# A change to a kernel

A Trainium2 kernel in raw Bass. Each change is traced through the code before it is run; then its result is given, and at the end why.

## The inputs

From the reference program:

~~~python
D_MODEL = 1024
BATCH = 1
SEQ = 256
DEPTH = 1
MEM_LEN = 256
EPS = 1e-6
SSD_HEADS = 16
SSD_HEAD_DIM = 64
SSD_WIDTH = SSD_HEADS * SSD_HEAD_DIM
SSD_GROUPS = 4
SSD_STATE = 128
CONV_WIDTH = 4
SSD_CHUNK = 128
CONV_CH = SSD_WIDTH + 2 * SSD_GROUPS * SSD_STATE
DA_HEADS = 8
DA_HEAD_DIM = 64
DA_V_DIM = 2 * DA_HEAD_DIM
DA_WIDTH = DA_HEADS * DA_V_DIM
Q_BLOCK = 128
NUM_BUCKETS = 32
MAX_DISTANCE = 128
IN_SIZES = (SSD_WIDTH, CONV_CH, SSD_HEADS, DA_WIDTH, DA_WIDTH, DA_WIDTH)
IN_WIDTH = SSD_WIDTH + CONV_CH + SSD_HEADS + 3 * DA_WIDTH
MIX_WIDTH = SSD_WIDTH + DA_WIDTH
CROSS_HEADS = 4
CROSS_HEAD_DIM = D_MODEL // CROSS_HEADS
D_FF = 2816
DEPTH_2 = 2
N_MIXERS = 4
N_MEM = 256
NEG = -1e30
D_FF_2 = ((8 * D_MODEL // 3 + 255) // 256) * 256
POOL_WINDOWS = (2, 4, 8, 16)
POOL_GROUP = D_MODEL // len(POOL_WINDOWS)
NSA_HEADS = 16
NSA_KV_HEADS = 4
NSA_HEAD_DIM = D_MODEL // NSA_HEADS
NSA_CMP_BLOCK = 32
NSA_CMP_STRIDE = 16
NSA_SEL_BLOCK = 64
NSA_N_SELECT = 16
def setup_inputs(seed=0):
    out = dict(first_inputs(seed))
    for name, value in second_inputs(seed + 1).items():
        if name != "x":
            out[name + "_2"] = value
    return out
def setup_inputs(seed=0):
    import zlib
    import numpy as np
    out = dict(_drawn_inputs(seed))
    spreads = {}
    factors = {'norm_ffn1_w': 4.556,
     'conv_b': 6.933,
     'd_skip': 6.235,
     'ssd_norm_w': 4.716,
     'lambda_k1': 3.31,
     'lambda_k2': 2.981,
     'subln_w': 6.307,
     'norm_cross_w': 8.0,
     'norm_mem_w': 8.0,
     'norm_ffn2_w': 8.0,
     'ffn1_norm_2': 5.314,
     'mix_norm_2': 3.936,
     'xattn_norm_2': 8.0,
     'mem_norm_2': 8.0,
     'ffn2_norm_2': 6.51,
     'pool_b_2': 3.233,
     'nsa_cmp_pos_2': 2.759,
     'final_norm_2': 2.806}
    for name, (base, spread) in spreads.items():
        noise = np.random.default_rng([zlib.crc32(name.encode()), seed]).standard_normal(out[name].shape)
        drawn = base * np.exp(spread * noise) if base else spread * noise
        out[name] = __import__('jax').numpy.asarray(drawn.astype(out[name].dtype))
    for name, factor in factors.items():
        out[name] = (out[name] * factor).astype(out[name].dtype)
    return out
~~~

## The kernel

This version passes the check below. Parts that the changes do not touch are left out, as marked.

~~~python
from contextlib import ExitStack
import math
import numpy as np
import concourse.bass as bass
from concourse import mybir
F32 = mybir.dt.float32
F32R = mybir.dt.float32r
BF16 = mybir.dt.bfloat16
ALU = mybir.AluOpType
ACT = mybir.ActivationFunctionType
AX_X = mybir.AxisListType.X
P = 128
S = 256
D = 1024
TT = S // P
KC = D // P
F = 2816
FI = F // 256
EPS = 1e-6
NEG = -1e30
RAW = 3
SPL = 3
SSD_HEADS, SSD_P, SSD_GROUPS, CONV_W = 16, 64, 4, 4
DA_HEADS, DA_DIM = 8, 64
BUCKETS, MAX_DIST = 32, 128
X_HEADS, X_DIM = 4, 256
NSA_HEADS, NSA_KV, NSA_DIM = 16, 4, 64
# ... lines 28 to 32 left out
STAGES = ["ffn", "mixer", "cross", "ffn",
          "ffn", "pool", "cross", "ffn",
# ... lines 35 to 40 stand in the diff
def _cols():
    at = 0
# ... lines 43 to 51 left out
K_IDENT, K_TRIU, K_SEGMASK, K_CAUSAL, K_CMPMASK, K_ANYVIS, K_ONES, K_FLIP, K_PAIR, K_INVCNT, NCONST = 0, 128, 256, 384, 640, 672, 674, 802, 930, 932, 996
# ... lines 53 to 55 left out
A_Z, A_XS, A_BT, A_CT, A_BTOK, A_XP, A_CV, A_XST, A_XDT = 2048, 4096, 6144, 7168, 8192, 8704, 9740, 10764, 11788
A_Q, A_K, A_V, A_BIAS, A_S, A_WT, A_MEM = 2048, 4096, 6144, 8192, 10240, 11264, 11776
A_YTMP = A_BTOK
# ... lines 59 to 64 stand in the diff
A_GATE, A_HID, A_DTW = 2048, 3072, 4096
ARENA = 13920
class Position:
    def __init__(self):
        self.tile = 0
        self.ffn = 0
        self.norm = 0
        self.split = 0
        self.chunks = 0
        self.stat = 0
        self.mem = 0
        self.rstd = 0
        self.sum = 0
        self.turn = 0
# ... lines 79 to 84 stand in the diff
    ctx = ExitStack()
    with ctx:
        def sb(name, shape, dt=F32):
            return ctx.enter_context(nc.sbuf_tensor(name, shape, dt))
        def sem(name):
            return ctx.enter_context(nc.semaphore(name))
# ... lines 91 to 96 left out
        mT_hi = sb("mT_hi", [P, KC, S], F32R)
        mT_lo = sb("mT_lo", [P, KC, S], F32R)
        h_hi = sb("h_hi", [P, 2, 2, S], F32R)
        h_lo = sb("h_lo", [P, 2, 2, S], F32R)
# ... lines 101 to 108 stand in the diff
        zeros = sb("zeros", [P, 512], BF16)
        ident16 = sb("ident16", [P, P], BF16)
# ... lines 111 to 113 left out
        minus_half = sb("minus_half", [P, 16])
# ... lines 115 to 117 left out
        arena = sb("arena", [P, ARENA])
        PS = ctx.enter_context(nc.psum_tensor("PS", [P, 8, 512], F32))
# ... lines 120 to 127 left out
                return v.rearrange("p (a b c) -> p a b c", a=shape[0], b=shape[1])
            return v
# ... lines 130 to 137 stand in the diff
        ident = con[:, K_IDENT:K_IDENT + P]
        nmax = small[:, 0:8].rearrange("p (a b) -> p a b", a=2)
        esum = small[:, 8:16].rearrange("p (a b) -> p a b", a=2)
        rsum = small[:, 16:24].rearrange("p (a b) -> p a b", a=2)
# ... lines 142 to 150 left out
        def heads(v, n, w):
            return v.unsqueeze(2).broadcast_to([P, n, w])
        def blk_parts(i):
            return [m[:, 4 * i:4 * i + 4, :].rearrange("p a b -> p (a b)")[:, 0:960] for m in (mT_hi, mT_lo)]
        def column(name, c=0, n=1):
            at = COLS[name][0] + c
            return col[:, at:at + n]
# ... lines 158 to 174 left out
        mhi_ready = sem("mhi_ready")
        mlo_ready = sem("mlo_ready")
# ... lines 177 to 185 left out
        rrow_ready = sem("rrow_ready")
        chunk_done = sem("chunk_done")
# ... lines 188 to 193 stand in the diff
        window_ready = sem("window_ready")
        setup_small = sem("setup_small")
        dtw_hi_ready = sem("dtw_hi_ready")
        dtw_ready = sem("dtw_ready")
        landed = [sem(f"landed{i}") for i in range(RAW)]
        hi_ready = sem("hi_ready")
        lo_ready = sem("lo_ready")
        tile_used = sem("tile_used")
# ... lines 202 to 216 left out
        tlo_ready = sem("tlo_ready")
# ... lines 218 to 243 left out
        tab_landed = sem("tab_landed")
# ... lines 245 to 273 left out
        logits_done = sem("logits_done")
        max_ready = sem("max_ready")
        exp_done = sem("exp_done")
        prob_ready = sem("prob_ready")
        prob_turned = sem("prob_turned")
        probT_ready = sem("probT_ready")
        pv_done = sem("pv_done")
        o_ready = sem("o_ready")
# ... lines 282 to 308 left out
        def _(pool):
# ... lines 310 to 318 left out
            def chain(instruction):
                steps[0] += 1
                instruction.then_inc(pool_step, 1)
                pool.wait_ge(pool_step, steps[0])
# ... lines 323 to 330 left out
            def statistic(dst, double=False):
# ... lines 332 to 344 left out
                if not double:
                    pool.tensor_tensor(dst, var, minus_half[:, 0:2], ALU.pow).then_inc(rcol_ready, 1)
                else:
                    chain(pool.tensor_tensor(r1, var, minus_half[:, 0:2], ALU.pow))
                    chain(pool.tensor_tensor(r2, r1, r1, ALU.mult))
                    chain(pool.tensor_tensor(r2, r2, var2, ALU.mult))
                    chain(pool.tensor_scalar(r2, r2, EPS, None, ALU.add))
# ... lines 352 to 366 stand in the diff
                    pool.dma_start(toep, tab[0:DA_HEADS, 1, :]).then_inc(tab_stored, 16)
                    xp, cv = area(A_XP, 2, 2, S + 3), area(A_CV, 2, 2, S)
                    for j in range(8):
                        pool.wait_ge(bank_free[j % 4], j // 4 + 2)
# ... lines 371 to 385 left out
                        pool.tensor_tensor(o, o, t[:, 0, :], ALU.add).then_inc(conv_pool_done, 1)
# ... lines 387 to 389 left out
                                   bass.AP(tensor=toep.tensor, offset=0, ap=[[1, P], [384, DA_HEADS], [1, S]])
                                   ).then_inc(bias_landed, 16)
# ... lines 392 to 399 stand in the diff
                elif stage == "nsa":
# ... lines 401 to 404 left out
        def _(pe):
# ... lines 406 to 410 left out
            def banks_free():
                for b in range(4):
                    if (n := (at.proj - b + 3) // 4) > 0:
                        pe.wait_ge(bank_free[b], n)
            def next_proj(src, rows_out, fresh=None, mid=None):
                if at.proj >= 4:
                    pe.wait_ge(bank_free[at.proj % 4], at.proj // 4)
                proj(at.tile, at.tile % SPL, 4 + at.proj % 4, src, rows_out, fresh, mid)
                at.tile += 1
                at.proj += 1
            def next_accumulate(hi, lo, k0, start, stop):
                accumulate(at.tile, at.tile % SPL, hi[:, k0:k0 + 2, :], lo[:, k0:k0 + 2, :], start, stop)
                at.tile += 1
            def statistic_sums(double=False):
                pe.wait_ge(acc_ready, at.stat + 1)
                for j in range(4 if double else 2):
                    last = pe.matmul(PS[:, 0, j:j + 1], acc[:, j // 2, (j % 2) * P:(j % 2 + 1) * P],
                                     con[:, K_ONES:K_ONES + 1], start=True, stop=True, skip_group_check=True)
                last.then_inc(sum_done, 1)
            def statistic_row(double=False):
                pe.wait_ge(diag_ready, at.stat + 1)
                for j in range(2 if double else 1):
                    last = pe.matmul(PS[:, 1, j * S:(j + 1) * S], con[:, K_ONES:K_ONES + P], diag[:, j, :],
                                     start=True, stop=True, skip_group_check=True)
                last.then_inc(row_done, 1)
                at.stat += 1
# ... lines 437 to 470 left out
            def turn(src, ready=None, base=0):
# ... lines 472 to 484 left out
                at.turn += 1
# ... lines 486 to 494 stand in the diff
                proj(n0, n0 % SPL, 4, "x", False, at.norm - 1)
                statistic_sums(double)
                proj(n0 + 1, (n0 + 1) % SPL, 5, "x", False, None, lambda: statistic_row(double))
                pe.wait_ge(rrow_ready, at.stat)
# ... lines 499 to 570 stand in the diff
                for d in range(KC):
                    for c in range(2):
                        k = d - d % 2 + c
                        w = k * 256 + (d % 2) * P
                        if d % 2 == 0:
                            pe.wait_ge(xlo_ready, KC * (at.norm - 1) + k + 1)
# ... lines 577 to 872 left out
        def _(act):
            at = Position()
            def split(n, slot, raw_slot, uses):
                act.wait_ge(landed[raw_slot], uses * 16)
                act.activation(w_hi[:, slot, :], raw[:, raw_slot, :], ACT.Copy).then_inc(hi_ready, 1)
            late, begun = [False], [False]
            def next_split():
                at.tile += 1
                split_behind()
# ... lines 882 to 890 left out
            def square(c, src, n, dst=sq, scale=1.0):
                act.activation(dst[:, c, :], src[:, c, :], ACT.Square, scale=scale
                               ).then_inc(sq_ready if dst is sq else sq2_ready, 1)
# ... lines 894 to 907 left out
            def presplit():
# ... lines 909 to 911 left out
                for c in range(KC):
                    act.wait_ge(x_ready, KC * (k - 1) + c + 1)
                    if GAINS[k] != "fnorm":
                        act.activation(xT_hi[:, c, :], x[:, c, :], ACT.Copy,
                                       scale=column(GAINS[k], c)).then_inc(xhi_ready, 1)
# ... lines 917 to 919 left out
                at.norm += 1
                late_split()
# ... lines 922 to 928 stand in the diff
                at.stat += 1
            def turn(name, hi, base=0):
                if at.tile:
                    act.wait_ge(tile_used, at.tile)
                for c in range(KC):
                    act.wait_ge(turned, 4 * at.turn + c // 2 + 1)
                    if base and c == 6:
                        act.wait_ge(tile_used, at.tile + 1)
                    w = column(name, c) if name != "subln2" else subln2
                    act.activation(hi[:, c, :], PS[:, base + c // 2, (c % 2) * 256:(c % 2 + 1) * 256], ACT.Copy,
                                   scale=w).then_inc(thi_ready, 1)
                at.turn += 1
                late_split()
            def ffn():
                n0, f0 = at.tile, at.ffn
                def silu(p, i):
                    act.wait_ge(silu_in, f0 + i + 1)
                    g = gate[:, p].rearrange("p a b -> p (a b)")
                    act.activation(g, g, ACT.Silu).then_inc(silu_done, 1)
                def hidden_hi(p, i):
                    act.wait_ge(hidden, f0 + i + 1)
                    act.activation(h_hi[:, p], hid[:, p], ACT.Copy).then_inc(hhi_ready, 1)
                def loop_split(n, slot, raw_slot, uses, used):
                    act.wait_ge(tile_used, used)
                    split(n, slot, raw_slot, uses)
                next_split()
                statistic_row(rrow, at.norm - 1 == DOUBLE)
# ... lines 956 to 976 stand in the diff
                    last = act.activation(out[:, m, :], PS[:, 4 + at.proj % 4, m * 256:(m + 1) * 256], func,
# ... lines 978 to 1034 stand in the diff
                bT, cT, prevT = area(A_BT, 2, 512), area(A_CT, 2, 512), area(A_PREV, 2, 512)
                at.stat += 1
# ... lines 1037 to 1239 left out
        def _(dve):
            at = Position()
            steps = [0]
            def chain(instruction):
                steps[0] += 1
                instruction.then_inc(dve_step, 1)
                dve.wait_ge(dve_step, steps[0])
            def split(n, slot, raw_slot):
                dve.wait_ge(hi_ready, n + 1)
                dve.tensor_tensor(w_lo[:, slot, :], raw[:, raw_slot, :], w_hi[:, slot, :],
                                  ALU.subtract).then_inc(lo_ready, 1)
            late, begun = [False], [False]
            def next_split():
                at.tile += 1
                split_behind()
# ... lines 1255 to 1262 left out
            def low_part(c, src, name, hi, lo, hi_done, lo_done, n):
                dve.wait_ge(hi_done, KC * n + c + 1)
                dve.scalar_tensor_tensor(lo[:, c, :], src[:, c, :], column(name, c), hi[:, c, :],
                                         ALU.mult, ALU.subtract).then_inc(lo_done, 1)
# ... lines 1267 to 1304 left out
            def statistic(dst, double=False):
# ... lines 1306 to 1309 left out
                dve.tensor_scalar(var, PS[:, 0, 0:2], 1.0 / D, EPS, ALU.mult, ALU.add).then_inc(var_ready, 1)
                dve.wait_ge(rcol_ready, n + 1)
                pair = [r1, dst] if double else [dst]
                for j, v in enumerate(pair):
                    last = dve.tensor_tensor(diag[:, j, :].rearrange("p (a b) -> p a b", a=2),
# ... lines 1315 to 1331 stand in the diff
            def pair(v, j):
                return v[:, 2 * j:2 * j + 2, :]
            def turn(name, hi, lo, base=0):
                for c in range(KC):
                    dve.wait_ge(thi_ready, KC * at.turn + 2 * (c // 2 + 1))
                    w = column(name, c) if name != "subln2" else subln2
                    dve.scalar_tensor_tensor(lo[:, c, :], PS[:, base + c // 2, (c % 2) * 256:(c % 2 + 1) * 256], w,
                                             hi[:, c, :], ALU.mult, ALU.subtract).then_inc(tlo_ready, 1)
                at.turn += 1
                late_split()
            def ffn():
                n0, f0 = at.tile, at.ffn
                row2 = rrow[:].unsqueeze(1).broadcast_to([P, 2, S])
                def scaled_gate(n, p):
                    dve.wait_ge(tile_used, n + 1)
                    dve.tensor_tensor(gate[:, p], PS[:, 4 + 2 * p, :].rearrange("p (a b) -> p a b", a=2), row2,
                                      ALU.mult).then_inc(silu_in, 1)
# ... lines 1349 to 1355 left out
                def hidden_lo(p, i):
                    dve.wait_ge(hhi_ready, f0 + i + 1)
                    dve.tensor_tensor(h_lo[:, p], hid[:, p], h_hi[:, p], ALU.subtract).then_inc(hlo_ready, 1)
# ... lines 1359 to 1361 left out
                dve.wait_ge(rrow_ready, at.stat)
                scaled_gate(n0, 0)
# ... lines 1364 to 1385 stand in the diff
            def mixer():
                xp, cv = area(A_XP, 2, 2, S + 3), area(A_CV, 2, 2, S)
# ... lines 1388 to 1423 left out
                for j in range(8):
# ... lines 1425 to 1431 stand in the diff
                    o = cv[:, j % 2, 0, :]
# ... lines 1433 to 1501 left out
                at.rstd += 1
# ... lines 1503 to 1512 stand in the diff
                units = [(h, t) for h in range(DA_HEADS) for t in range(TT)]
                u0, n = at.unit, len(units)
# ... lines 1515 to 1585 left out
            def duplicate(dst, shift):
# ... lines 1587 to 1596 left out
                last.then_inc(bank_free[b], 1)
                at.proj += 1
                next_split()
            def nsa():
                q, kk = area(A_Q, KC, S), area(A_KK, NSA_KV, 2, S)
                dve.tensor_copy(ident16[:], ident).then_inc(n_masks, 1)
                dve.tensor_copy(cmask16[:], con[:, K_CAUSAL + P:K_CAUSAL + 2 * P]).then_inc(n_masks, 1)
# ... lines 1604 to 1610 stand in the diff
                for i, c2 in enumerate((A_KC2, A_VC2)):
                    p = at.proj - 2 + i
                    dve.wait_ge(bank_free[p % 4], p // 4 + 1)
# ... lines 1614 to 1657 left out
                for i in range(n + 3):
# ... lines 1659 to 1684 left out
                    if i >= 4 and i % 2 == 0:
                        c = (i - 4) // 2
                        dve.wait_ge(n_ohi, c + 1)
                        dve.tensor_tensor(mT_lo[:, c, :], PS[:, 6 + c % 2, 0:S], mT_hi[:, c, :],
                                          ALU.subtract).then_inc(n_olo, 1)
                for j in range(3):
                    next_split()
# ... lines 1692 to 1730 stand in the diff
                if i and STAGES[i - 1] == "ffn":
# ... lines 1732 to 1752 left out
def _tiles_k1024(w):
    n = w.shape[1] // 256
    return np.ascontiguousarray(w.reshape(8, P, n, 256).transpose(2, 1, 0, 3)).reshape(n, P, 2048)
def _tiles_k256(w):
    n = w.shape[0] // 256
    return np.ascontiguousarray(w.reshape(n, 2, P, D).transpose(0, 2, 1, 3)).reshape(n, P, 2048)
def _ffn_tiles(w_in, w_out):
    g, u, o = _tiles_k1024(w_in[:, :F]), _tiles_k1024(w_in[:, F:]), _tiles_k256(w_out)
    order = [g[0], u[0]]
# ... lines 1762 to 1769 left out
    con = np.zeros((P, NCONST), np.float32)
# ... lines 1771 to 1798 left out
def kernel(**inp):
# ... lines 1800 to 1809 left out
    tiles = []
    w_mix, w_nsa = a["w_in_mix"][0], a["nsa_w_in_2"][0]
    for stage in STAGES:
        if stage == "ffn":
            tiles += _ffn_tiles(*ffns[n_ffn])
            n_ffn += 1
# ... lines 1816 to 1822 stand in the diff
        elif stage == "pool":
# ... lines 1824 to 1842 left out
        at, n = COLS[name]
        cols[:, at:at + n] = _feature_cols(v)
    con, onehot = _constants()
# ... lines 1846 to 1850 left out
    mems = np.stack([_feature_chunks(a["mem"][0]), _feature_chunks(a["mem_2"][0])])
# ... lines 1852 to 1861 left out
~~~

## The check

Each version is built for the chip and then run in the instruction-level simulator with its race detector on. The run must end, and the outputs must be finite and agree with the reference within bounds. A version can fail by a data race, a semaphore race, a deadlock, NaN or inf, wrong values, a read of memory that it has not written, or a refusal by the build. The simulator fills memory that was never written with NaN and refuses most reads of bytes that still belong to an earlier tile.

## Change 1, to the kernel above

~~~diff
--- before.py
+++ after.py
@@ -35,6 +35,7 @@
           "ffn", "nsa", "cross", "ffn", "finalnorm"]
 TILES = {"ffn": T_FFN, "mixer": T_MIXIN + T_MIXOUT, "cross": T_XKV + T_XQO, "pool": T_POOL,
          "nsa": T_NSAIN + T_NSAOUT, "finalnorm": 0}
+X_ORDER = ["q0", "q1", "k0", "v0", "k1", "v1", "q2", "k2", "v2", "q3", "k3", "v3"]
 GAINS = ["ffn0", "mix0", "crossn0", "ffn1", "bnorm_ffn2", "mix1", "crossn1", "ffn3", "ffn4", "mix2", "crossn2", "ffn5", "fnorm"]
 DOUBLE = 4
 COLS = {}
@@ -59,6 +60,8 @@
 A_SEG, A_XDTE, A_PREV = A_XST, A_XP, A_CV
 A_TAB = 13000
 A_HP, A_WIN = 2048, 4224
+A_MEM2, A_MSQ = 4608, 6656
+A_XS2, A_XWT = 10240, 11264
 A_KC2, A_VC2, A_KK, A_VS, A_VW = 4096, 5120, 6144, 8192, 8704
 A_BLK, A_S3, A_WT3 = 9216, 9216, 4096
 A_PC, A_PCT, A_KBD, A_VBD, A_HIDC, A_W2, A_GATES = 11264, 11776, 12288, 12416, 12672, 13312, 13824
@@ -79,6 +82,7 @@
         self.src = 0
         self.proj = 0
         self.unit = 0
+        self.head = 0
 def program(nc, weights, cols, consts, rows, dtw, w2c, relb, onehot, x_in, mems, out, toep):
     total = sum(TILES[s] for s in STAGES)
     nt = weights.shape[0]
@@ -101,8 +105,8 @@
         acc = sb("acc", [P, 2, S])
         diag = sb("diag", [P, 2, S])
         rrow = sb("rrow", [P, S])
-        mrow = sb("mrow", [P, S])
-        stat = sb("stat", [P, 16])
+        mrows = sb("mrows", [P, 2, S])
+        stat = sb("stat", [P, 20])
         col = sb("col", [P, NCOLS])
         con = sb("con", [P, NCONST])
         row = sb("row", [P, NROWS])
@@ -130,8 +134,11 @@
         xn = area(A_XN, TT, D)
         memx = area(A_MEM, KC, S)
         sq, sq2 = area(A_SQ, KC, S), area(A_SQ2, KC, S)
-        rcol, mcol, var, var2 = (stat[:, i:i + 2] for i in (0, 2, 4, 6))
+        rcol, var, var2 = (stat[:, i:i + 2] for i in (0, 4, 6))
         r1, r2 = stat[:, 8:10], stat[:, 10:12]
+        mcols, mvar = stat[:, 12:16], stat[:, 16:20]
+        mem_sq = [sq, area(A_MSQ, KC, S)]
+        mem_in = [memx, area(A_MEM2, KC, S)]
         gate = area(A_GATE, 2, 2, S)
         hid = area(A_HID, 2, 2, S)
         dtw_raw = area(A_DTW, KC, 64)
@@ -188,6 +195,24 @@
         scaled = sem("scaled")
         bank_free = [sem(f"bank_free{i}") for i in range(4)]
         gain_ready = sem("gain_ready")
+        msq_ready = sem("msq_ready")
+        macc_ready = sem("macc_ready")
+        msum_done = sem("msum_done")
+        mvar_ready = sem("mvar_ready")
+        mcol_ready = sem("mcol_ready")
+        mdiag_ready = sem("mdiag_ready")
+        mrow_done = sem("mrow_done")
+        mrow_ready = sem("mrow_ready")
+        mstat_landed = sem("mstat_landed")
+        x_logits = sem("x_logits")
+        x_max = sem("x_max")
+        x_exp = sem("x_exp")
+        x_prob = sem("x_prob")
+        x_turned = sem("x_turned")
+        x_probT = sem("x_probT")
+        x_pv = sem("x_pv")
+        x_ohi = sem("x_ohi")
+        x_olo = sem("x_olo")
         up_scaled = sem("up_scaled")
         conv_pool_done = sem("conv_pool_done")
         group_scaled = sem("group_scaled")
@@ -352,15 +377,31 @@
                     chain(pool.tensor_tensor(r2, r2, minus_half[:, 0:2], ALU.pow))
                     pool.tensor_tensor(dst, r1, r2, ALU.mult).then_inc(rcol_ready, 1)
                 at.stat += 1
+            def memory_statistics():
+                pool.wait_ge(hi_ready, 8)
+                for i in range(2):
+                    pool.dma_start(mem_in[i], mems[i]).then_inc(mstat_landed, 16)
+                for i in range(2):
+                    v = mem_sq[i]
+                    pool.wait_ge(msq_ready, i + 1)
+                    chain(pool.tensor_tensor(v[:, 0:4, :], v[:, 0:4, :], v[:, 4:8, :], ALU.add))
+                    chain(pool.tensor_tensor(v[:, 0:2, :], v[:, 0:2, :], v[:, 2:4, :], ALU.add))
+                    pool.tensor_tensor(acc[:, i, :], v[:, 0, :], v[:, 1, :], ALU.add).then_inc(macc_ready, 1)
+                pool.wait_ge(mvar_ready, 1)
+                pool.tensor_tensor(mcols, mvar, minus_half[:, 0:4], ALU.pow).then_inc(mcol_ready, 1)
             def load_mem():
                 pool.dma_start(memx[:], mems[0 if at.mem == 0 else 1]).then_inc(mem_landed, 16)
                 at.mem += 1
             for i, stage in enumerate(STAGES):
                 after = STAGES[i + 1] if i + 1 < len(STAGES) else None
-                if stage == "cross" and STAGES[i - 1] != "mixer":
+                if stage == "cross" and STAGES[i - 1] == "nsa":
                     pool.wait_ge(x_ready, KC * (i - 1) + 1)
                     load_mem()
+                if stage == "pool":
+                    load_mem()
                 statistic(rcol, i == DOUBLE)
+                if i == 0:
+                    memory_statistics()
                 if stage == "mixer":
                     pool.wait_ge(tab_ready, 1)
                     tab = area(A_TAB, 2, 384)
@@ -392,8 +433,6 @@
                     reciprocal_roots(8)
                     load_mem()
                     reciprocal_roots(16)
-                elif stage == "cross":
-                    statistic(mcol)
                 elif stage == "pool":
                     pool.wait_ge(group_scaled, 1)
                     windows(pool, 3, chain, window_ready)
@@ -486,9 +525,6 @@
             def ffn():
                 n0, f0 = at.tile, at.ffn
                 double = at.norm - 1 == DOUBLE
-                def gate_up(n, slot, p):
-                    proj(n, slot, 4 + 2 * p, "x", False)
-                    proj(n + 1, (slot + 1) % SPL, 5 + 2 * p, "x", False)
                 def down(n, slot, p, i, stop):
                     pe.wait_ge(hlo_ready, f0 + i + 1)
                     accumulate(n, slot, h_hi[:, p], h_lo[:, p], False, stop)
@@ -499,72 +535,115 @@
                 for b in range(4):
                     pe.matmul(PS[:, b, :], zeros[:, 0:P], zeros[:, :], start=True, stop=False,
                               skip_group_check=True)
-                with pe.Fori(0, (FI - 1) // 2) as it:
-                    for s in range(2):
-                        n = it * 6 + (n0 + 2 + 3 * s)
-                        gate_up(n, (n0 + 2) % SPL, (1 + s) % 2)
-                        down(n + 2, (n0 + 4) % SPL, s, it * 2 + s, False)
+                def pair(it, s, mid=None):
+                    n = it * 6 + (n0 + 2 + 3 * s)
+                    p = (1 + s) % 2
+                    proj(n, (n0 + 2) % SPL, 4 + 2 * p, "x", False)
+                    if mid:
+                        mid()
+                    proj(n + 1, (n0 + 3) % SPL, 5 + 2 * p, "x", False)
+                    down(n + 2, (n0 + 4) % SPL, s, it * 2 + s, False)
+                for a, b in ((0, 2), (2, 4)) if f0 == 0 else ((0, 5),):
+                    with pe.Fori(a, b) as it:
+                        for s in range(2):
+                            pair(it, s)
+                if f0 == 0:
+                    pe.wait_ge(macc_ready, 2)
+                    for j in range(4):
+                        last = pe.matmul(PS[:, 7, j:j + 1], acc[:, j // 2, (j % 2) * P:(j % 2 + 1) * P],
+                                         con[:, K_ONES:K_ONES + 1], start=True, stop=True, skip_group_check=True)
+                    last.then_inc(msum_done, 1)
+                    pair(4, 0, lambda: pe.wait_ge(mvar_ready, 1))
+                    pair(4, 1)
+                    pe.wait_ge(mdiag_ready, 1)
+                    for i in range(2):
+                        last = pe.matmul(PS[:, 6, i * S:(i + 1) * S], con[:, K_ONES:K_ONES + P], diag[:, i, :],
+                                         start=True, stop=True, skip_group_check=True)
+                    last.then_inc(mrow_done, 1)
                 at.norm += 1
                 down(n0 + T_FFN - 1, (n0 + T_FFN - 1) % SPL, 0, FI - 1, True)
+                if f0 == 0:
+                    pe.wait_ge(mrow_ready, 1)
                 at.tile += T_FFN
                 at.ffn += FI
             def cross():
+                q, k, v = area(A_Q, KC, S), area(A_K, KC, S), area(A_V, TT, D)
+                s, wT = area(A_XS2, 2, TT, S), area(A_XWT, 2, TT, S)
+                p0, h0 = at.proj, at.head
+                def bank(name):
+                    return 4 + (p0 + X_ORDER.index(name)) % 4
+                def evacuated(name):
+                    p = p0 + X_ORDER.index(name)
+                    pe.wait_ge(bank_free[p % 4], p // 4 + 1)
+                def logits(h, b):
+                    evacuated(f"q{h}")
+                    evacuated(f"k{h}")
+                    for t in range(TT):
+                        for c in range(2):
+                            last = pe.matmul(PS[:, b, t * S:(t + 1) * S], q[:, 2 * h + c, t * P:(t + 1) * P],
+                                             k[:, 2 * h + c, :], start=c == 0, stop=c == 1, skip_group_check=True)
+                    last.then_inc(x_logits, 1)
+                def turn_probs(h, b):
+                    pe.wait_ge(x_prob, h0 + h + 1)
+                    for t in range(TT):
+                        for m in range(TT):
+                            last = pe.transpose(PS[:, b, m * S + t * P:m * S + (t + 1) * P],
+                                                s[:, h % 2, t, m * P:(m + 1) * P], ident)
+                    last.then_inc(x_turned, 1)
+                def weigh(h, b):
+                    evacuated(f"v{h}")
+                    pe.wait_ge(x_probT, h0 + h + 1)
+                    for c in range(2):
+                        at0 = h * X_DIM + c * P
+                        for m in range(TT):
+                            last = pe.matmul(PS[:, b, c * S:(c + 1) * S], v[:, m, at0:at0 + P], wT[:, h % 2, m, :],
+                                             start=m == 0, stop=m == 1, skip_group_check=True)
+                    last.then_inc(x_pv, 1)
+                def result(h):
+                    next_accumulate(h_hi[:, h % 2], h_lo[:, h % 2], 0, h == 0, h == 3)
                 next_proj("x", False, at.norm - 1)
                 statistic_sums()
                 next_proj("x", False, None, statistic_row)
-                for j in range(2):
-                    next_proj("x", False)
+                pe.wait_ge(rrow_ready, at.stat)
                 next_proj("m", False, at.mem)
-                statistic_sums()
-                next_proj("m", False, None, statistic_row)
+                next_proj("m", True)
+                next_proj("m", False)
+                logits(0, 0)
+                next_proj("m", True)
+                turn_probs(0, 2)
+                next_proj("x", False)
+                weigh(0, 3)
+                next_proj("m", False)
+                logits(1, 1)
+                next_proj("m", True)
+                pe.wait_ge(x_probT, h0 + 1)
+                turn_probs(1, 2)
+                next_proj("x", False)
+                pe.wait_ge(x_olo, h0 + 1)
+                weigh(1, 3)
+                next_proj("m", False)
+                pe.wait_ge(x_exp, h0 + 1)
+                logits(2, 0)
+                next_proj("m", True)
+                evacuated("v2")
+                turn_probs(2, bank("v2"))
+                evacuated("q3")
+                logits(3, bank("q3"))
+                pe.wait_ge(x_olo, h0 + 2)
+                at.norm += 1
+                result(0)
+                evacuated("k3")
+                weigh(2, bank("k3"))
+                pe.wait_ge(x_probT, h0 + 3)
+                turn_probs(3, bank("v2"))
+                result(1)
+                weigh(3, bank("v3"))
+                pe.wait_ge(x_olo, h0 + 3)
+                result(2)
+                pe.wait_ge(x_olo, h0 + 4)
+                result(3)
                 at.mem += 1
-                for j in range(2):
-                    next_proj("m", False)
-                for j in range(4):
-                    next_proj("m", True)
-                q, k, v = area(A_Q, KC, S), area(A_K, KC, S), area(A_V, TT, D)
-                s, wT = area(A_S, 2, S), area(A_WT, 2, TT, P)
-                units = [(h, t) for h in range(X_HEADS) for t in range(TT)]
-                u0 = at.unit
-                banks_free()
-                pe.wait_ge(rrow_ready, at.stat)
-                def logits(i):
-                    h, t = units[i]
-                    if i >= 2:
-                        pe.wait_ge(exp_done, u0 + i - 1)
-                    for c in range(2):
-                        last = pe.matmul(PS[:, i % 2, 0:S], q[:, 2 * h + c, t * P:(t + 1) * P],
-                                         k[:, 2 * h + c, :], start=c == 0, stop=c == 1)
-                    last.then_inc(logits_done, 1)
-                logits(0)
-                for i in range(len(units) + 2):
-                    if i + 1 < len(units):
-                        logits(i + 1)
-                    if 1 <= i <= len(units):
-                        j = i - 1
-                        pe.wait_ge(prob_ready, u0 + j + 1)
-                        if j >= 2:
-                            pe.wait_ge(probT_ready, u0 + j - 1)
-                        for b in range(TT):
-                            last = pe.transpose(PS[:, 2 + j % 2, b * P:(b + 1) * P],
-                                                s[:, j % 2, b * P:(b + 1) * P], ident)
-                        last.then_inc(prob_turned, 1)
-                    if i >= 2:
-                        j = i - 2
-                        h, t = units[j]
-                        pe.wait_ge(probT_ready, u0 + j + 1)
-                        if j >= 2:
-                            pe.wait_ge(o_ready, u0 + j - 1)
-                        for b in range(TT):
-                            last = pe.matmul(PS[:, 4 + j % 2, 0:X_DIM], wT[:, j % 2, b, :],
-                                             v[:, b, h * X_DIM:(h + 1) * X_DIM], start=b == 0, stop=b == TT - 1)
-                        last.then_inc(pv_done, 1)
-                at.unit += len(units)
-                turn(xn, (o_ready, at.unit))
-                pe.wait_ge(tlo_ready, KC * at.turn)
-                at.norm += 1
-                for j in range(4):
-                    next_accumulate(mT_hi, mT_lo, 2 * j, j == 0, j == 3)
+                at.head += X_HEADS
             def pool_stage():
                 n, slot = at.tile, at.tile % SPL
                 pe.wait_ge(lo_ready, n + 1)
@@ -922,7 +1001,7 @@
             def statistic_row(dst, double=False):
                 act.wait_ge(row_done, at.stat + 1)
                 if double:
-                    act.activation(mrow[:], PS[:, 1, 0:S], ACT.Copy)
+                    act.activation(acc[:, 1, :], PS[:, 1, 0:S], ACT.Copy)
                     act.activation(dst[:], PS[:, 1, S:2 * S], ACT.Copy).then_inc(rrow_ready, 1)
                 else:
                     act.activation(dst[:], PS[:, 1, 0:S], ACT.Copy).then_inc(rrow_ready, 1)
@@ -956,21 +1035,33 @@
                 silu(0, 0)
                 next_split()
                 hidden_hi(0, 0)
-                with act.Fori(0, (FI - 1) // 2) as it:
+                def pair(it, s):
+                    r = n0 + 2 + 3 * s
+                    def ahead(j):
+                        n = r + j + SPL
+                        loop_split(None, n % SPL, n % RAW, it * (6 // RAW) + (n // RAW + 1), it * 6 + (r + j + 1))
+                    ahead(0)
+                    silu((1 + s) % 2, it * 2 + (1 + s))
+                    ahead(1)
+                    hidden_hi((1 + s) % 2, it * 2 + (1 + s))
+                    ahead(2)
+                for a, b in ((0, 2), (2, 4)) if f0 == 0 else ((0, 5),):
+                    with act.Fori(a, b) as it:
+                        for s in range(2):
+                            pair(it, s)
+                    if f0 == 0 and a == 0:
+                        act.wait_ge(mstat_landed, 32)
+                        for i in range(2):
+                            act.activation(mem_sq[i], mem_in[i], ACT.Square).then_inc(msq_ready, 1)
+                if f0 == 0:
                     for s in range(2):
-                        r = n0 + 2 + 3 * s
-                        def ahead(j):
-                            n = r + j + SPL
-                            loop_split(None, n % SPL, n % RAW, it * (6 // RAW) + (n // RAW + 1), it * 6 + (r + j + 1))
-                        ahead(0)
-                        silu((1 + s) % 2, it * 2 + (1 + s))
-                        ahead(1)
-                        hidden_hi((1 + s) % 2, it * 2 + (1 + s))
-                        ahead(2)
+                        pair(4, s)
+                    act.wait_ge(mrow_done, 1)
+                    act.activation(mrows[:].rearrange("p a b -> p (a b)"), PS[:, 6, :], ACT.Copy).then_inc(mrow_ready, 1)
                 at.tile = n0 + T_FFN
                 late[0] = True
                 at.ffn += FI
-            def evacuate(out, func=ACT.Copy, scale=rcol):
+            def evacuate(out, func=ACT.Copy, scale=rcol, split_next=True):
                 act.wait_ge(rcol_ready, at.stat)
                 act.wait_ge(tile_used, at.tile + 1)
                 for m in range(TT):
@@ -978,57 +1069,73 @@
                                           scale=scale[:, m:m + 1])
                 last.then_inc(bank_free[at.proj % 4], 1)
                 at.proj += 1
-                next_split()
+                if split_next:
+                    next_split()
             def evacuated():
                 at.proj += 1
                 next_split()
             def cross():
                 v = area(A_V, TT, D)
-                s, wT = area(A_S, 2, S), area(A_WT, 2, S)
-                evacuated()
+                s, wT = area(A_XS2, 2, TT, S), area(A_XWT, 2, 512)
+                p0, h0, n0 = at.proj, at.head, at.tile
+                mi = min(at.mem, 1)
+                def bank(name):
+                    return 4 + (p0 + X_ORDER.index(name)) % 4
+                def value(h, split_next=True):
+                    evacuate(v[:, :, h * 256:(h + 1) * 256], scale=mcols[:, 2 * mi:2 * mi + 2], split_next=split_next)
+                def exponential(h, b):
+                    p = h % 2
+                    act.wait_ge(x_max, h0 + h + 1)
+                    for t in range(TT):
+                        last = act.activation(s[:, p, t, :], PS[:, b, t * S:(t + 1) * S], ACT.Exp,
+                                              bias=nmax[:, p, t:t + 1], scale=X_DIM ** -0.5,
+                                              accum_out=esum[:, p, t:t + 1])
+                    last.then_inc(x_exp, 1)
+                def turned_probs(h, b):
+                    act.wait_ge(x_turned, h0 + h + 1)
+                    act.activation(wT[:, h % 2, :], PS[:, b, :], ACT.Copy).then_inc(x_probT, 1)
+                def result_hi(h, b):
+                    act.wait_ge(x_pv, h0 + h + 1)
+                    if h >= 2:
+                        act.wait_ge(tile_used, n0 + 12 + h - 1)
+                    act.activation(h_hi[:, h % 2].rearrange("p a b -> p (a b)"), PS[:, b, :], ACT.Copy).then_inc(x_ohi, 1)
                 act.wait_ge(mem_landed, 16 * (at.mem + 1))
                 for c in range(KC):
                     act.activation(mT_hi[:, c, :], memx[:, c, :], ACT.Copy,
                                    scale=column(f"memn{at.mem}", c)).then_inc(mhi_ready, 1)
-                    if c == 1:
-                        statistic_row(rrow)
-                at.mem += 1
-                evacuated()
-                for c in range(KC):
-                    square(c, memx, 0)
+                statistic_row(rrow)
                 for j in range(3):
                     evacuated()
-                statistic_row(mrow)
-                for j in range(3):
-                    evacuated()
-                for j in range(4):
-                    evacuate(v[:, :, j * 256:(j + 1) * 256], scale=mcol)
-                u0, n = at.unit, X_HEADS * TT
-                for i in range(n + 2):
-                    if i < n:
-                        if i >= 2:
-                            act.wait_ge(prob_turned, u0 + i - 1)
-                        act.wait_ge(max_ready, u0 + i + 1)
-                        act.activation(s[:, i % 2, :], PS[:, i % 2, 0:S], ACT.Exp, bias=nmax[:, i % 2, 0:1],
-                                       scale=X_DIM ** -0.5, accum_out=esum[:, i % 2, 0:1]).then_inc(exp_done, 1)
-                    if 1 <= i <= n:
-                        j = i - 1
-                        act.wait_ge(prob_turned, u0 + j + 1)
-                        if j >= 2:
-                            act.wait_ge(pv_done, u0 + j - 1)
-                        act.activation(wT[:, j % 2, :], PS[:, 2 + j % 2, 0:S], ACT.Copy).then_inc(probT_ready, 1)
-                    if i >= 2:
-                        j = i - 2
-                        h, t = j // TT, j % TT
-                        act.wait_ge(pv_done, u0 + j + 1)
-                        act.activation(xn[:, t, h * X_DIM:(h + 1) * X_DIM], PS[:, 4 + j % 2, 0:X_DIM],
-                                       ACT.Copy).then_inc(o_ready, 1)
-                at.unit += n
-                turn("ones", mT_hi)
-                for j in range(3):
-                    next_split()
+                act.wait_ge(mrow_ready, 1)
+                value(0)
+                evacuated()
+                exponential(0, 0)
+                value(1)
+                turned_probs(0, 2)
+                evacuated()
+                result_hi(0, 3)
+                evacuated()
+                exponential(1, 1)
+                value(2)
+                turned_probs(1, 2)
+                evacuated()
+                result_hi(1, 3)
+                evacuated()
+                exponential(2, 0)
+                value(3, False)
+                turned_probs(2, bank("v2"))
+                next_split()
+                exponential(3, bank("q3"))
+                next_split()
+                result_hi(2, bank("k3"))
+                turned_probs(3, bank("v2"))
+                next_split()
+                result_hi(3, bank("v3"))
+                next_split()
                 at.tile += 1
                 late[0] = True
+                at.mem += 1
+                at.head += X_HEADS
             def mixer():
                 z, xp, cv = area(A_Z, TT, D), area(A_XP, 2, 2, S + 3), area(A_CV, 2, 2, S)
                 xsT, xs, btok = area(A_XST, 2, 512), area(A_XS, TT, D), area(A_BTOK, 512)
@@ -1315,17 +1422,18 @@
                                              ident.unsqueeze(1).broadcast_to([P, 2, P]), heads(v, 2, P), ALU.mult)
                 last.then_inc(diag_ready, 1)
                 at.stat += 1
-            def evacuate(out, row, factor=None):
+            def evacuate(out, row, factor=None, split_next=True):
                 dve.wait_ge(tile_used, at.tile + 1)
                 b = at.proj % 4
                 src = PS[:, 4 + b, :].rearrange("p (a b) -> p a b", a=2)
-                row2 = row[:].unsqueeze(1).broadcast_to([P, 2, S])
+                row2 = row.unsqueeze(1).broadcast_to([P, 2, S])
                 if factor is None:
                     dve.tensor_tensor(out, src, row2, ALU.mult).then_inc(bank_free[b], 1)
                 else:
                     dve.scalar_tensor_tensor(out, src, factor, row2, ALU.mult, ALU.mult).then_inc(bank_free[b], 1)
                 at.proj += 1
-                next_split()
+                if split_next:
+                    next_split()
             def evacuated():
                 at.proj += 1
                 next_split()
@@ -1364,22 +1472,36 @@
                 product(n0, 0, 0)
                 if double:
                     for c in range(KC):
-                        dve.scalar_tensor_tensor(x[:, c, :], x[:, c, :], column("bnorm", c), mrow[:], ALU.mult, ALU.mult)
+                        dve.scalar_tensor_tensor(x[:, c, :], x[:, c, :], column("bnorm", c), acc[:, 1, :], ALU.mult, ALU.mult)
                 next_split()
                 hidden_lo(0, 0)
-                with dve.Fori(0, (FI - 1) // 2) as it:
-                    for s in range(2):
-                        r = n0 + 2 + 3 * s
-                        def ahead(j):
-                            n = r + j + SPL
-                            split(it * 6 + n, n % SPL, n % RAW)
-                        p = (1 + s) % 2
-                        scaled_gate(it * 6 + r, p)
-                        ahead(0)
-                        product(it * 6 + r, p, it * 2 + (1 + s))
-                        ahead(1)
-                        hidden_lo(p, it * 2 + (1 + s))
-                        ahead(2)
+                def pair(it, s):
+                    r = n0 + 2 + 3 * s
+                    def ahead(j):
+                        n = r + j + SPL
+                        split(it * 6 + n, n % SPL, n % RAW)
+                    p = (1 + s) % 2
+                    scaled_gate(it * 6 + r, p)
+                    ahead(0)
+                    product(it * 6 + r, p, it * 2 + (1 + s))
+                    ahead(1)
+                    hidden_lo(p, it * 2 + (1 + s))
+                    ahead(2)
+                for a, b in ((0, 2), (2, 4)) if f0 == 0 else ((0, 5),):
+                    with dve.Fori(a, b) as it:
+                        for s in range(2):
+                            pair(it, s)
+                if f0 == 0:
+                    dve.wait_ge(msum_done, 1)
+                    dve.tensor_scalar(mvar, PS[:, 7, 0:4], 1.0 / D, EPS, ALU.mult, ALU.add).then_inc(mvar_ready, 1)
+                    pair(4, 0)
+                    dve.wait_ge(mcol_ready, 1)
+                    for i in range(2):
+                        last = dve.tensor_tensor(diag[:, i, :].rearrange("p (a b) -> p a b", a=2),
+                                                 ident.unsqueeze(1).broadcast_to([P, 2, P]),
+                                                 heads(mcols[:, 2 * i:2 * i + 2], 2, P), ALU.mult)
+                    last.then_inc(mdiag_ready, 1)
+                    pair(4, 1)
                 at.tile = n0 + T_FFN
                 late[0] = True
                 at.ffn += FI
@@ -1425,7 +1547,7 @@
                     if j >= 2:
                         dve.wait_ge(conv_pool_done, j - 1)
                     p = at.proj
-                    evacuate(xp[:, j % 2, :, 3:S + 3], rrow)
+                    evacuate(xp[:, j % 2, :, 3:S + 3], rrow[:])
                     if j >= 2:
                         dve.wait_ge(xbc_ready, j - 1)
                     dve.wait_ge(bank_free[p % 4], p // 4 + 1)
@@ -1503,10 +1625,10 @@
                 at.sum += 8
                 q, k = area(A_Q, KC, S), area(A_K, KC, S)
                 for j in range(4):
-                    evacuate(pair(q, j), rrow)
+                    evacuate(pair(q, j), rrow[:])
                 turn("ssd_norm", mT_hi, mT_lo)
                 for j in range(4):
-                    evacuate(pair(k, j), rrow)
+                    evacuate(pair(k, j), rrow[:])
                 for j in range(4):
                     evacuated()
                 s, bias = area(A_S, 2, 2, S), area(A_BIAS, DA_HEADS, S)
@@ -1604,7 +1726,7 @@
                 statistic(rcol)
                 dve.wait_ge(rrow_ready, at.stat)
                 for j in range(4):
-                    evacuate(pair(q, j), rrow, NSA_DIM ** -0.5)
+                    evacuate(pair(q, j), rrow[:], NSA_DIM ** -0.5)
                 for c2 in (A_KC2, A_VC2):
                     duplicate(area(c2, NSA_KV, S), 1)
                 blk = area(A_BLK, 2, 16, 4, NCMP)
@@ -1692,39 +1814,65 @@
                 at.tile += 1
                 late[0] = True
             def cross():
-                s, q, k = area(A_S, 2, S), area(A_Q, KC, S), area(A_K, KC, S)
+                s, q, k = area(A_XS2, 2, TT, S), area(A_Q, KC, S), area(A_K, KC, S)
+                p0, h0 = at.proj, at.head
+                mrow = mrows[:, min(at.mem, 1), :]
+                def bank(name):
+                    return 4 + (p0 + X_ORDER.index(name)) % 4
+                def maximum(h, b):
+                    v = nmax[:, h % 2, 0:2]
+                    dve.wait_ge(x_logits, h0 + h + 1)
+                    chain(dve.tensor_reduce(v, PS[:, b, :].rearrange("p (a b) -> p a b", a=2), AX_X, ALU.max,
+                                            negate=True))
+                    dve.tensor_scalar(v, v, X_DIM ** -0.5, None, ALU.mult).then_inc(x_max, 1)
+                def probability(h):
+                    p = h % 2
+                    dve.wait_ge(x_exp, h0 + h + 1)
+                    chain(dve.reciprocal(rsum[:, p, 0:2], esum[:, p, 0:2]))
+                    dve.tensor_tensor(s[:, p], s[:, p], heads(rsum[:, p, 0:2], 2, S), ALU.mult).then_inc(x_prob, 1)
+                def result_lo(h, b):
+                    dve.wait_ge(x_ohi, h0 + h + 1)
+                    dve.tensor_tensor(h_lo[:, h % 2].rearrange("p a b -> p (a b)"), PS[:, b, :],
+                                      h_hi[:, h % 2].rearrange("p a b -> p (a b)"), ALU.subtract).then_inc(x_olo, 1)
+                for c in range(KC):
+                    low_part(c, memx, f"memn{at.mem}", mT_hi, mT_lo, mhi_ready, mlo_ready, at.mem)
                 statistic(rcol)
                 dve.wait_ge(rrow_ready, at.stat)
-                for j in range(4):
-                    evacuate(pair(q, j), rrow)
-                    for c in range(2 * j, 2 * j + 2):
-                        low_part(c, memx, f"memn{at.mem}", mT_hi, mT_lo, mhi_ready, mlo_ready, at.mem)
-                at.mem += 1
-                statistic(mcol)
-                dve.wait_ge(rrow_ready, at.stat)
-                for j in range(4):
-                    evacuate(pair(k, j), mrow)
-                for j in range(4):
-                    evacuated()
-                u0, n = at.unit, X_HEADS * TT
-                for i in range(n + 1):
-                    if i < n:
-                        b = nmax[:, i % 2, 0:1]
-                        dve.wait_ge(logits_done, u0 + i + 1)
-                        chain(dve.tensor_reduce(b, PS[:, i % 2, 0:S], AX_X, ALU.max, negate=True))
-                        dve.tensor_scalar(b, b, X_DIM ** -0.5, None, ALU.mult).then_inc(max_ready, 1)
-                    if i >= 1:
-                        j = i - 1
-                        dve.wait_ge(exp_done, u0 + j + 1)
-                        chain(dve.reciprocal(rsum[:, j % 2, 0:1], esum[:, j % 2, 0:1]))
-                        dve.tensor_scalar(s[:, j % 2, :], s[:, j % 2, :], rsum[:, j % 2, 0:1], None,
-                                          ALU.mult).then_inc(prob_ready, 1)
-                at.unit += n
-                turn("ones", mT_hi, mT_lo)
-                for j in range(3):
-                    next_split()
+                evacuate(pair(q, 0), rrow[:])
+                evacuate(pair(q, 1), rrow[:])
+                dve.wait_ge(mrow_ready, 1)
+                evacuate(pair(k, 0), mrow)
+                evacuated()
+                evacuate(pair(k, 1), mrow, split_next=False)
+                maximum(0, 0)
+                next_split()
+                probability(0)
+                evacuated()
+                evacuate(pair(q, 2), rrow[:])
+                result_lo(0, 3)
+                evacuate(pair(k, 2), mrow, split_next=False)
+                maximum(1, 1)
+                next_split()
+                probability(1)
+                evacuated()
+                evacuate(pair(q, 3), rrow[:])
+                result_lo(1, 3)
+                evacuate(pair(k, 3), mrow, split_next=False)
+                maximum(2, 0)
+                next_split()
+                probability(2)
+                evacuated()
+                maximum(3, bank("q3"))
+                probability(3)
+                next_split()
+                result_lo(2, bank("k3"))
+                next_split()
+                result_lo(3, bank("v3"))
+                next_split()
                 at.tile += 1
                 late[0] = True
+                at.mem += 1
+                at.head += X_HEADS
             dve.memset(zeros[:], 0.0).then_inc(prep, 1)
             first_presplit()
             for i, stage in enumerate(STAGES):
@@ -1816,7 +1964,8 @@
         elif stage == "cross":
             k, v, q, o = crosses[n_cross]
             n_cross += 1
-            tiles += [*_tiles_k1024(q), *_tiles_k1024(k), *_tiles_k1024(v), *_tiles_k256(o)]
+            parts = {"q": _tiles_k1024(q), "k": _tiles_k1024(k), "v": _tiles_k1024(v)}
+            tiles += [*(parts[name[0]][int(name[1])] for name in X_ORDER), *_tiles_k256(o)]
         elif stage == "mixer":
             tiles += [*_tiles_k1024(w_mix[:, :3072]), *_tiles_k1024(w_mix[:, 3088:]),
                       *_tiles_k256(a["w_out_mix"][0])]
~~~

### Trace

1. The hunks in order.
   - `X_ORDER`: a new tile order for the cross stage. New arena offsets are `A_MEM2`, `A_MSQ`, `A_XS2`, `A_XWT`. `Position.head` is added.
   - `mrow` becomes `mrows [P,2,S]`, `stat` grows to 20 columns, `mcol` is removed, and `mcols`, `mvar`, `mem_sq`, `mem_in` are added.
   - 18 semaphores are added.
   - Pool: `memory_statistics` in stage 0; the second `load_mem` moves to the start of "pool"; the cross statistic on `mcol` goes.
   - PE: the ffn loop is split for `f0 == 0`, with matmuls into banks 7 and 6; `cross` is rewritten per head.
   - ACT and DVE: the same split and rewrite. The double norm keeps its row in `acc[:, 1, :]`. `evacuate` takes `split_next`, and DVE rows become APs.
   - Host: cross tiles follow `X_ORDER`.

2. Arena. `dtw_raw` covers 4096..4608, `A_MEM2` 4608..6656, `A_MSQ` 6656..8704, `memx` 11776..13824. Gate and hid are 2048..4096. These do not collide. `A_TAB` 13000..13768 lies inside `memx`, which is now filled during stage 0. Could the table already sit there? The fill of `tab` is left out; only its use after `tab_ready` in the mixer is printed. This stays an unseen point. `stat` slices 12:16 and 16:20 are disjoint from r1 and r2 and end at 20.

3. First ffn, loading and squaring. Pool waits `hi_ready` 8 after `statistic` and starts two DMAs on `mstat_landed`. ACT waits for 32, the full count of both, so no partial count can pass. ACT reaches that wait after trips 0 and 1 of its loop, by which time many more than 8 splits are done. Pool's own `statistic` ended before, so its reading of `sq` is over. It also took `var_ready`, which follows PE's read of `acc`, so rewriting `acc[:, 0]` is ordered. The in-place adds are chained.

4. First ffn, bank 7. `pair(3,1)` ends with `down` for i=7, waiting `hlo_ready` 8. Index 7 came from `pair(3,0)` in banks 6 and 7, so both have been read. PE writes `PS[:, 7, 0:4]`; `pair(4,0)` projects into bank 6, waits `mvar_ready`, then uses bank 7. DVE takes `msum_done` before its `pair(4,0)`. Cycle? PE needs `lo_ready` of tiles 26 to 28, split by DVE in `pair(3,1)` (18 + 5 + 3 + j). Those precede DVE's wait. No cycle.

5. First ffn, bank 6. DVE waits `mcol_ready` and writes `diag` before `pair(4,1)`. PE's `pair(4,1)` runs `down` for i=9 (`hlo_ready` 10), freeing bank 6, then writes both halves. The second `start=True` clears bits only, as the Trainium skill's PSUM page says, and neither half accumulates further. ACT copies after `mrow_done`; PE waits `mrow_ready` before leaving. ACT's last look-ahead needs `tile_used` of `pair(4,1)`, already issued. The last tile index n0+34 is the same as under `Fori(0, 5)`.

6. Double norm. `acc[:, 1, :]` is written by ACT after `row_done`, hence after PE summed both halves. DVE reads it after `rrow_ready`. Pool's next non-double statistic comes only after x has been updated. Ordered.

7. Counters in cross. The second statistic is dropped in Pool, PE, ACT and DVE alike, and `turn` and `unit` in the three engines that kept them. Tiles on ACT: 3 + 8 splits to k3, then one after turned(2), exp(3), turned(3), result_hi(3), plus one: 16. DVE: 12, then 3, then 1: 16. PE: 12 projections and 4 results. `proj` is 12 on each, in the order q0 q1 k0 v0 k1 v1 q2 k2 v2 q3 k3 v3. All agree with the host list.

8. The memory parts. ACT now writes `mT_hi` without a preceding `evacuated()`. Is the previous stage's PE read of it over? ACT's `presplit` waits `x_ready`, which depends on the finished accumulation. DVE's `low_part` needs only `mhi_ready`; ACT needs only `mem_landed`. PE's row wait comes after both. No cycle. The pool-stage load has no `x_ready` wait, but Pool has passed the statistics of stages 3 and 4, which follow every read of `memx` in the first cross. `mems` indices 0, 1, 1 match `min(at.mem, 1)`.

9. Overlap. `A_XWT` has 2*2*256 = 1024 columns, 11264..12288, so `wT[:, 1]` lies over `memx` chunks 0 and 1. ACT writes it in `turned_probs(1)`, after DVE's `low_part` (through `x_prob`) and after its own copies. The next load is stages later, or behind `x_ready`. Closed.

10. Per-head reuse. `s[0]` is rewritten by exp(2) after ACT took `x_turned` 1. `wT[0]` is rewritten after `x_pv` 1 in result_hi(0). `nmax[0]` is rewritten by maximum(2) after `x_exp` 1. `esum[0]` is rewritten after `x_max` 3, which follows probability(0). `h_hi[0]` for h=2 waits `tile_used` n0+13, that is result(0); h=3 waits n0+14. `h_lo` follows through `x_ohi`.

11. Banks 0 to 3 before result(0). Bank 0 (logits 2): `x_prob` 3 was taken in `turn_probs(2)`. Bank 1: `x_prob` 2. Bank 2: `x_probT` 2 in weigh(1). Bank 3: `pe.wait_ge(x_olo, h0 + 2)`. All four are free. The late banks of v2, q3, k3 and v3 are each guarded by `evacuated`, and v2's second use by `x_probT` 3.

12. Deadlock in the tail. PE `turn_probs(2)` needs exp(2), which ACT does before value(3). ACT's split after exp(3) needs result(0), which PE issues right after logits(3). PE `turn_probs(3)` needs probability(3), ahead of DVE's split. PE weigh(3) needs turned_probs(3), before ACT's wait for result(1), which PE issues before weigh(3). No ring. Early trips: v1 needs tile 5's split, made after k0; turn_probs(0) needs exp(0), after ACT's k1 split. They run.

13. Values. wT columns `m*S + t*P` match the ACT copy of 512. `weigh` yields dims by queries, matching `_tiles_k256` rows 256h. Softmax keeps its scale and sums per t. k is scaled by `mrow`, v by `mcols`. Operands: Pool touches no PSUM; each DVE instruction has one PSUM input. Semaphore and SBUF totals cannot be formed; growth is about 1 KiB per partition.

14. No printed line gives a fault. The riskiest new access is the accumulation into banks 0 to 3 while heads 2 and 3 are still in flight, closed by `pe.wait_ge(x_olo, h0 + 2)` and by moving the later heads to banks 4 to 7. What remains is the unseen fill of `tab` against the early load of `memx`. The forecast is a pass.

Verdict before the run: it passes the check (chance of passing: 77 in 100).

### Result

The version failed with a data race.

~~~text
RaceCondition: Single-core race (core 0)
WRITE(arena) without proper synchronization with prior op WRITE(arena) that updates tab_landed to 16, but this WRITE only waited on tab_landed >= 0. Both are SDMA packets (numbered per (queue, engine) ring, over the whole run, in the order their producers registered them): prior is packets on SWDGE queue 0 (qPoolDynamic) engines 0,1,2,3,4,5,6,7,8,9,10 (#1 on engine 0); current is packets on SWDGE queue 0 (qPoolDynamic) engines 0,1,2,3,4,5,6,7,8,9,10,11,12,13,14,15 (#3 on engine 0): the two DMAs spray these bytes over their engines differently (or the simulator does not know which engine moves  [cut]
Prior Instruction I-118 :  PL DMACopy out=[dt.float32@arena_set+13000:[[13920, 33], [1, 384]]] in=[dt.float32@onehot_set:[[384, 33], [1, 384]]] queue=qPoolDynamic mode=Copy oob_is_err=True cce_op=AluOpType.bypass single_packet=False ant_dge_precooked=False  update:S[tab_landed]+=16
Current Instruction I-145 :  PL DMACopy wait:S[hi_ready]>=8 out=[dt.float32@arena_set+11776:[[13920, 128], [1, 2048]]] in=[dt.float32@mems_set:[[2048, 128], [1, 2048]]] queue=qPoolDynamic mode=Copy oob_is_err=True cce_op=AluOpType.bypass single_packet=False ant_dge_precooked=False  update:S[mstat_landed]+=16
~~~

## Trying a fix

Step 2 left this open: prior I-118 fills `tab` at 13000 under `tab_landed`, and current I-145 writes `mem_in[0]`, 11776..13824, knowing only `tab_landed >= 0`. The table must survive until the mixer, so a wait cannot suffice; the scratch copy moves to 10952..13000. The message is cut.

~~~diff
--- before.py
+++ after.py
@@ -61,5 +61,5 @@
 A_TAB = 13000
 A_HP, A_WIN = 2048, 4224
-A_MEM2, A_MSQ = 4608, 6656
+A_MEM1, A_MEM2, A_MSQ = 10952, 4608, 6656
 A_XS2, A_XWT = 10240, 11264
 A_KC2, A_VC2, A_KK, A_VS, A_VW = 4096, 5120, 6144, 8192, 8704
@@ -139,5 +139,5 @@
         mcols, mvar = stat[:, 12:16], stat[:, 16:20]
         mem_sq = [sq, area(A_MSQ, KC, S)]
-        mem_in = [memx, area(A_MEM2, KC, S)]
+        mem_in = [area(A_MEM1, KC, S), area(A_MEM2, KC, S)]
         gate = area(A_GATE, 2, 2, S)
         hid = area(A_HID, 2, 2, S)
~~~

The first memory copy ends at column 13000, where `tab` begins, and stays above `A_MSQ`, which ends at 8704. The mixer loads `memx` again, so nothing needs the early copy there. New risk lies in columns 10952 to 11776: the offset of `sq` is left out, though it is likely below 2048. A second fault in the rewritten cross stage could also have been hidden. A pass is somewhat more likely than not. Chance of passing: 66 in 100.

The patched version passed the check.

The run confirms that with the first early load at columns 10952 to 13000 the race on the table is gone; the patched version was not run on a chip. It cures the overlap, adds no wait, and keeps both loads in the first ffn. That nothing left out lives in 10952 to 11776 was partly a guess, `sq` included. By the printed areas, any 2048 columns from 8704 to 13000 would serve as well.

## Why change 1 failed

The Trainium skill's DMA page gives the rule: nothing orders DMAs across engines, and only the full completion count shows that a DMA's data has landed. A wait on the fill alone would still let the load destroy the table before its use.

Before the change, the first load of `memx` stood in the mixer, in Pool code after `tab_ready` and the store of the table to `toep`.

A chip would likely be harmed (not run). The table is still needed in the mixer, and the early load overwrites both rows.

The trace in hindsight. Step 2 saw the overlap but left it as "an unseen point", and step 14 forecast a pass over it.

The line that fills the table is left out, but the printed lines still pointed to the fault. The mixer does `pool.wait_ge(tab_ready, 1)` and then stores `tab[0:DA_HEADS, 1, :]`, so the table's area is still in use there. `memory_statistics` runs in stage 0 and waits on `hi_ready`, on no table semaphore. Unless the fill is issued only after the early load has landed, that load can overwrite the table before the store or race with the fill. The left-out line decides this, and the message shows the fill, I-118, as the prior of the two DMAs.

Of the two new DMAs, step 3 checked that both land before ACT reads them, and not what they overwrite. The counts in steps 7 and 9 recount correctly.

To carry over. When a load into a shared arena is moved earlier, list every other area inside its column range that is live at the new time, and find the wait that orders the load against both that area's fill and its last read.
